# SSM block and windowed attention block, each with a squared-ReLU MLP

A Trainium2 kernel in Tile, and a series of changes to it. Each change is traced through the code, then its result is given.

The residual stream lives in eight SBUF tiles tagged `x0` to `x7`, in pool `g` with one slot per tag, and the work is a list of jobs whose `mid` prepares operands and whose `mm` issues matmuls. Each MLP up-projection is built from seven products of half-size operands, every operand split into a high and a low float32r part, with partial sums in the PSUM pools `A` and `q`. For the MLP after attention, `square` transposes four residual tiles into one PSUM bank and ScalarE writes the sum of squares into one column of `Z.sq`. `scale` adds the two halves and forms `self.rtok`, which `bcast_tok` spreads for the evacuations, while `late2` reuses the residual slots for the last operand sets. The framework tracks reads and writes of tiles and emits the semaphores, and a new tile of a tag with one slot waits until every accessor of the old one is done.

## The kernel

This version passes the check below. Parts that the changes do not touch are left out, as marked.

~~~python
import math
from contextlib import ExitStack
import numpy as np
from concourse import mybir
import concourse.bass as bass
F=mybir.dt.float32; R=mybir.dt.float32r; I32=mybir.dt.int32
AF=mybir.ActivationFunctionType; OP=mybir.AluOpType
P=128; D=1024; NT=1056; NB=352; NH=528; KT=8; DFF=4096; EPS=1e-6
G=64; LC=8; NCH=128
SLOT=2176
TOK=[128*j for j in range(8)]+[NT-P]
NEG=-1e30
SLOPES=[float(2.0**(-8.0*(h+1)/16)) for h in range(16)]
def host_consts():
    p=np.arange(128)
    c=np.zeros((128,128+16+128+2+4+8),np.float32)
    c[:,:128]=np.eye(128)
    c[:,128:144]=(p[:,None]%16==np.arange(16)[None])
    c[0,144:144+64]=1; c[1,144+64:144+128]=1
    c[:,272]=p<64; c[:,273]=p>=64
    hq=p%32
    for v in range(4): c[:,274+v]=np.where(hq<16,np.array(SLOPES,np.float32)[4*v+np.minimum(hq,15)//4],1.0)
# ... lines 23 to 40 left out
class Core:
    def __init__(self, ctx, tc, I, consts):
        self.tc=tc; self.nc=nc=tc.nc; self.ctx=ctx; self.I=I
        g=self.g=ctx.enter_context(tc.tile_pool(name="g",bufs=1))
        self.pools=ExitStack(); ctx.enter_context(self.pools)
        self.dp=ctx.enter_context(tc.tile_pool(name="dp",bufs=1,space=bass.MemoryType.DRAM))
        ctx.enter_context(tc.manual_schedule())
        self.x=[g.tile([P,NT],F,name=f"x{i}",tag=f"x{i}") for i in range(KT)]
        self.nsm=0
        self.small=g.tile([P,248],F,name="small")
        self.C=consts
        self.cst=g.tile([P,286],F,name="cst"); nc.sync.dma_start(self.cst,consts['cst'])
# ... lines 53 to 58 left out
        self.gcol=g.tile([P,48],F,name="gcol")
        self.ex=g.tile([P,1216],F,name="ex"); self.ex2=g.tile([P,256],F,name="ex2")
        self.accs=g.tile([P,2*NT],F,name="accs"); self.acc=self.accs[:,0:NT]; self.sqx=self.accs[:,NT:2*NT]
        self.new_rt()
        self.cs=g.tile([P,32],F,name="cs")
# ... lines 64 to 72 left out
    def psum(self, **tags):
        self.pools.close()
        self.pp={t:self.pools.enter_context(self.tc.tile_pool(name="ps_"+t,bufs=n,space=bass.MemoryType.PSUM,reuse_waits="tile")) for t,n in tags.items()}
    auxtag="aux"
    def bank(self, tag=None):
        tag=tag or self.auxtag
        return self.pp[tag].tile([P,512],F,name="b_"+tag,tag="b_"+tag)
    def slot(self, i, dt=F, shape=(P,SLOT)):
        return self.g.tile(list(shape),dt,name=f"S{i}",tag=f"S{i}")
    def wt(self, i, dt=F, shape=(P,1024)):
        return self.g.tile(list(shape),dt,name=f"W{i}",tag=f"W{i}")
    def hl(self, i):
        return self.slot(i,R,(P,2,NT))
    def new_rt(self):
        self.rt=self.g.tile([P,2464],F,name="rt",tag="rt")
        self.rbc=self.rt[:,0:NT]; self.tqa=self.rt[:,NT:2464]
        self.tq=[self.tqa[:,i*NB:(i+1)*NB] for i in range(4)]
    def sm(self,n):
        a=self.small[:,self.nsm:self.nsm+n]; self.nsm+=n; assert self.nsm<=248; return a
    def load(self, i, ap, kt, m):
        t=self.wt(i,F,(P,kt,m))
        self.nc.sync.dma_start(t,ap)
        return t
    def split(self, i, raw, gam=None, eng=None):
# ... lines 97 to 106 left out
        return hi,lo
    def prep(self, jobs):
        raws={}; ws={}; wid={}; lru=[0,1,2]
        at={}
        for i,j in enumerate(jobs):
            if j.get('w') is None: continue
            c=j.get('wid',lru[0]); lru.remove(c); lru.append(c); wid[i]=c
            at.setdefault(i-j.get('la',3),[]).append((0,i))
            at.setdefault(i-j.get('sa',2),[]).append((1,i))
        def loads(k):
            for o,i in at.get(k,[]):
                if o==0: raws[i]=self.load(wid[i],*jobs[i]['w'])
        def splits(k):
            for o,i in at.get(k,[]):
                if o==1: ws[i]=self.split(wid[i],raws.pop(i),jobs[i].get('gam'),jobs[i].get('eng'))
        return jobs,ws,loads,splits
# ... lines 123 to 133 left out
    def acc_tile(self):
        return [self.bank("acc") for _ in range(3)]
# ... lines 136 to 154 left out
    def nb(self,ap,i): return ap[:,i*NB:(i+1)*NB]
    def tmp(self):
        t=self.tq[self.ntq%4]; self.ntq+=1; return t
# ... lines 158 to 161 left out
    def xpart(self, x, t, gam, p, eng=None):
        nc=self.nc
        if gam is None:
            if p==0: nc.scalar.copy(t[:,0,:],x)
            else: (eng or nc.vector).tensor_tensor(t[:,1,:],x,t[:,0,:].bitcast(F),op=OP.subtract)
        else:
            if p==0: nc.scalar.mul(t[:,0,:],x,gam)
            else: nc.vector.scalar_tensor_tensor(t[:,1,:],x,gam,t[:,0,:].bitcast(F),op0=OP.mult,op1=OP.subtract)
    def xsq(self, x, first, tmp=None):
        nc=self.nc; tmp=self.sqx if tmp is None else tmp
        if first: nc.scalar.square(self.acc,x)
        else:
            nc.scalar.square(tmp,x)
            nc.vector.tensor_tensor(self.acc,self.acc,tmp,op=OP.add)
    def rms_tok(self):
        nc=self.nc
        ps=self.bank()
        for j in range(9):
            nc.tensor.matmul(ps[:,j:j+1],self.acc[:,TOK[j]:TOK[j]+P],self.ones,start=True,stop=True)
        return self.rstd(ps)
    def rstd(self, ps):
        nc=self.nc; r=self.rtok
        nc.vector.tensor_scalar(r,ps[:,:9],1.0/D,EPS,op0=OP.mult,op1=OP.add)
        nc.gpsimd.tensor_tensor(r,r,self.mhalf[:,:9],op=OP.pow)
        return r
    def bcast_tok(self, r, dst):
        nc=self.nc
        for j0,n in ((0,4),(4,4),(8,1)):
            ps=self.bank()
            for j in range(j0,j0+n):
                nc.tensor.transpose(ps[:,(j-j0)*P:(j-j0+1)*P],r[:,j:j+1].to_broadcast([P,P]),self.ident)
            if n>1: nc.scalar.copy(dst[:,j0*P:(j0+n)*P],ps)
            else: nc.scalar.copy(dst[:,1024:1056],ps[:,96:128])
    def s_ops(self, gam, xd, B):
        nc=self.nc; V=nc.vector; A=nc.scalar; mult,add,sub=OP.mult,OP.add,OP.subtract
        op=[{} for _ in range(4)]; Z=lambda:None
        lo=lambda m: self.x[m][:,0:NH]; up=lambda m: self.x[m][:,NH:NT]
        sc={}
        def two(i):
            t=self.slot(i,R); return [t[:,1088*u:1088*u+NT].rearrange("p (a n) -> p a n",a=2) for u in range(2)]
        def xt(m): return self.g.tile([P,2,NH],R,name=f"xo{m}",tag=f"x{m}")
        def hi(j,n,dst,src,g=None):
            op[j][n]=dst
            if g is None: A.copy(dst[:,0],src)
            else: A.mul(dst[:,0],src,g)
            def low():
                if g is None: V.tensor_tensor(dst[:,1],src,dst[:,0].bitcast(F),op=sub)
                else: V.scalar_tensor_tensor(dst[:,1],src,g,dst[:,0].bitcast(F),op0=mult,op1=sub)
            return low
        ga=lambda j: gam[:,2*j:2*j+1]; gb=lambda j: gam[:,2*j+1:2*j+2]
        stt=V.scalar_tensor_tensor
        def diff(j): V.tensor_tensor(sc[j][0],up(2*j),lo(2*j),op=sub)
        def gx(j): A.mul(sc[j][1],up(2*j+1),gb(j))
        def s2(j): stt(sc[j][2],sc[j][0],ga(j),sc[j][1],op0=mult,op1=sub)
        def s4(j): stt(sc[j][0],lo(2*j+1),gb(j),sc[j][2],op0=mult,op1=add)
        def s3(j): stt(sc[j][2],up(2*j),ga(j),sc[j][1],op0=mult,op1=sub)
        def own(j):
            l=[hi(j,'3',xt(2*j+1),sc[j][1]),hi(j,'4',xt(2*j),sc[j][0])]
            for f in l: f()
        def full(j,t12,b,t3):
            diff(j); l5=hi(j,'5',t12[1],sc[j][0],ga(j)); gx(j); l1=hi(j,'1',b[0],lo(2*j),ga(j))
            s2(j); l5(); l6=hi(j,'6',t12[0],sc[j][2]); l2=hi(j,'2',b[1],lo(2*j+1),gb(j))
            l1(); s4(j); l6(); l2(); s3(j); l7=hi(j,'7',t3,sc[j][2]); own(j); l7()
        def ready(m):
            self.xsq(self.x[m],m==0)
            nc.sync.dma_start(xd[m],self.x[m])
            if m==1:
                Z.e=self.g.tile([P,592],F,name="exb",tag="exb")[:,0:NH]
                for j in range(4): sc[j]=[self.ex[:,0:NH],self.ex[:,NH:2*NH],Z.e]
                Z.h=two(12); full(0,two(10),two(B[0]),Z.h[0])
            if m==3: full(1,two(11),two(B[1]),Z.h[1])
        def free(k):
            if k==0:
                t=two(8); diff(2); l5=hi(2,'5',t[1],sc[2][0],ga(2)); gx(2); s2(2); l5(); l6=hi(2,'6',t[0],Z.e); s4(2); l6(); s3(2)
            if k==1:
                t=two(B[2]); l=[hi(2,'1',t[0],lo(4),ga(2)),hi(2,'2',t[1],lo(5),gb(2))]
                for f in l: f()
                own(2)
            if k==2: Z.b=two(B[3]); hi(3,'1',Z.b[0],lo(6),ga(3))()
            if k==3: Z.h=two(1); hi(2,'7',Z.h[0],Z.e)()
            if k==4: Z.t=two(3); diff(3); hi(3,'5',Z.t[1],sc[3][0],ga(3))()
        def late(n):
            if n==0: l2=hi(3,'2',Z.b[1],lo(7),gb(3)); gx(3); s2(3); l6=hi(3,'6',Z.t[0],Z.e); l2(); s4(3); l6()
            if n==1: s3(3); own(3); hi(3,'7',Z.h[1],Z.e)()
        def part(m,a,b,p):
            if (m,'b') not in sc:
                if m//2 not in sc: sc[m//2]=two(B[m//2])
                sc[m,'b']=op[m//2]['12'[m%2]]=sc[m//2][m%2]
            self.xpart(self.x[m][:,a:b],sc[m,'b'][:,:,a:b],gam[:,m:m+1],p)
        def begin(E):
            Z.e=self.g.tile([P,592],F,name="exb",tag="exb")[:,0:NH]
            Z.t=[two(i) for i in (7,9,10,11)]; Z.h=two(12)+two(8)
            w=self.wt(1); a,b=E
            for j,l in enumerate(((self.acc[:,0:NH],self.acc[:,NH:NT],w[:,0:NH]),(self.ex[:,0:NH],self.ex[:,NH:2*NH],Z.e),
                (a[:,0:NH],a[:,NH:NT],b[:,0:NH]),(b[:,NH:NT],b[:,1088:1088+NH],b[:,1088+NH:1088+NT]))): sc[j]=list(l)
            Z.todo=[]; Z.l={}; Z.sq=self.sm(18)
        def ready2(m):
            self.nc.sync.dma_start(xd[m],self.x[m])
            part(m,512,NH,0)
            j=m//2
            if m%2: gx(j); diff(j); l5=hi(j,'5',Z.t[j][1],sc[j][0],ga(j))
            part(m,512,NH,1)
            for _ in range(2-m%2): Z.todo and Z.todo.pop(0)()
            for i in {4:(0,1),5:(2,3,4),6:(5,6),7:(7,8)}.get(m,()): square(i)
            if m%2:
                l=[]
                def a(): s2(j); l.append(hi(j,'6',Z.t[j][0],sc[j][2]))
                Z.todo+=[a,l5,lambda: l[0]()]
        def square(i):
            f,j=divmod(i,9)
            pb=self.bank(("pt","sc")[i%2] if f==0 else "aux")
            for k in range(4): nc.tensor.transpose(pb[:,P*k:P*k+P],self.x[4*f+k][:,TOK[j]:TOK[j]+P],self.ident)
            A.activation(pb,pb,AF.Square,accum_out=Z.sq[:,i:i+1])
        def late2(n):
            if n<4: s4(n); s3(n); Z.l[n]=[hi(n,'4',Z.o(2*n),sc[n][0]),hi(n,'7',Z.h[n],sc[n][2]),hi(n,'3',Z.o(2*n+1),sc[n][1])]
            else:
                for j in range(4): Z.l[j][n-4]()
        def scale(): V.tensor_tensor(self.rtok,Z.sq[:,0:9],Z.sq[:,9:18],op=add); self.rstd(self.rtok)
        Z.scale=scale; Z.o=xt; Z.part=part; Z.begin=begin; Z.ready=ready2; Z.square=square; Z.late=late2
        return op,ready,free,late,Z
    def mlp_s(self, w_up, w_down, sops, xd, final, EV, OD, TAG, WID, R3, att=False):
        nc=self.nc; V=nc.vector; A=nc.scalar; T=nc.tensor; jobs=[]; Z=lambda:None
        op,ready,free,late=sops[:4]
        hd=self.dp.tile([32,P,NT],F,name="hd")
        wv=w_up.rearrange("(j a k) m -> a k j m",a=2,k=P)
        raw={}; sets={}; S={}
        def load(p):
            ts=[self.wt(0,F,(P,4,256)),self.wt(2,F,(P,4,256))] if p%2==0 else [self.wt(1,F,(P,4,256)),Z.E[0].rearrange("p (j m) -> p j m",j=4)]
            for a in range(2): nc.sync.dma_start(ts[a],wv[a][:,:,256*p:256*p+256])
            raw[p]=ts
        ORD0='1256473'; ORD='1265743'
        def prep(p,n,later=False):
            r1,r2=raw[p]; i=(ORD if p else ORD0).index(n)
            w=self.wt(TAG[i],R,(P,2,4,P)) if i!=2 else Z.w6
            a11,a21,a12,a22=r1[:,:,0:P],r1[:,:,P:256],r2[:,:,0:P],r2[:,:,P:256]
            if n in '56' and (p,1) not in S:
                S[p,1]=Z.s[0]; V.tensor_tensor(Z.s[0],a21,a22,op=OP.add)
            if n=='1': src=a11
            if n=='2': src=a12
            if n=='4': src=a22
            if n=='5': src=Z.s[0]
            if n=='6': src=Z.s[1]; V.tensor_tensor(src,a11,Z.s[0],op=OP.subtract)
            if n=='7': src=Z.s[2]; V.tensor_tensor(src,a21,a11,op=OP.subtract)
            if n=='3': src=Z.s[3]; V.tensor_tensor(src,a12,Z.s[1],op=OP.add)
            A.copy(w[:,0],src)
            sets[p,n]=w
            low=lambda: V.tensor_tensor(w[:,1],src,w[:,0].bitcast(F),op=OP.subtract)
            if later: return low
            low()
        def prod(p,n,js,bank,start,stop,mid=None):
            w=sets[p,n]
            for j in js:
                if mid: mid(j)
                o=op[j][n]
                for part,q in ((0,0),(1,0),(0,1)):
                    for h in range(2):
                        T.matmul(bank[:,h,0:264],w[:,q,j,:],o[:,part,264*h:264*h+264],start=start and j==js[0] and part==0 and q==0,stop=stop and j==js[-1] and q==1,skip_group_check=True)
        v2=lambda ap: ap.rearrange("p (h n) -> p h n",h=2)
        ns=[0,0]
        def tot(a,bank):
            s=self.tqa[:,NH*(ns[0]%2):NH*(ns[0]%2)+NH]; ns[0]+=1
            V.tensor_tensor(v2(s),v2(a),bank[:,:,0:264],op=OP.add); return s
        def emit(s,p,i,h):
            V.scalar_tensor_tensor(s,s,0.0,self.rbc[:,NH*h:NH*h+NH],op0=OP.max,op1=OP.mult)
            q=Z.st[ns[1]%4]; ns[1]+=1
            A.square(q,s); nc.sync.dma_start(hd[2*p+i][:,NH*h:NH*h+NH],q)
        c1,u2,u3=self.sqx[:,0:NH],self.sqx[:,NH:NT],self.ex[:,0:NH]
        def room(k):
            if k==5: t=self.slot(R3[0]); Z.E=[t[:,0:1024],t[:,1088:2112]]; Z.f=[t]
            if k==6: Z.w6=self.slot(R3[1],R)[:,0:1024].rearrange("p (a j m) -> p a j m",a=2,j=4)
            if k==7:
                t=self.slot(R3[2]); Z.E+=[t[:,0:1024]]; Z.f+=[t]
                if att: sops[4].begin(Z.f)
                Z.st=[t[:,1088+NH*i:1088+NH*i+NH] for i in range(2)]+[self.ex[:,NH:2*NH],sops[4].e]
            if k in (5,7): Z.s=[e[:,512*i:512*i+512].rearrange("p (j m) -> p j m",j=4) for e in Z.E[1:3] for i in range(2)]
            if k==6 and not att: prep(0,'5')
        def pair(p):
            b={}
            def q(n): b[n]=self.pp["q"].tile([P,2,512],F,name="b_q",tag="b_q"); return b[n]
            def slot(n):
                def mm(_):
                    if n=='1':
                        b['A']=self.pp["A"].tile([P,2,512],F,name="b_A",tag="b_A")
                        def m1(j):
                            for i in range(3 if j else 0): sops[4].square(6+3*j+i)
                        prod(p,'1',range(4),b['A'],True,True,m1 if p==0 and att else None)
                        return lambda: A.copy(v2(c1),b['A'][:,:,0:264])
                    if n=='2':
                        prod(p,'2',range(4),q('2'),True,True)
                        return lambda: emit(tot(c1,b['2']),p,0,0)
                    if n=='2a': prod(p,'2',range(3),q('2'),True,True)
                    if n=='2b':
                        if att: prod(p,'2',range(4),q('2'),True,True,lambda j: None)
                        else: prod(p,'2',(3,),b['2'],False,True)
                        def f(): b['s']=tot(c1,b['2'])
                        return f
                    if n=='5': prod(p,'5',range(4),q('5'),True,True,(lambda j: self.rms_tok() if j==0 else None) if p==0 and not att else None)
                    if n=='4a': prod(p,'4',(0,1),q('4'),True,True)
                    if n=='4b':
                        prod(p,'4',(2,3),b['4'],False,True)
                        def f():
                            emit(b['s'],p,0,0); emit(b['s2'],p,1,1); emit(tot(u3,b['4']),p,1,0)
                        return f
                    if n=='4':
                        prod(p,'4',range(4),q('4'),True,True)
                        return lambda: emit(tot(u3,b['4']),p,1,0)
                    if n=='6':
                        prod(p,'6',range(4),b['A'],False,True)
                        return lambda: A.copy(v2(u2),b['A'][:,:,0:264])
                    if n=='7':
                        prod(p,'7',range(4),b['A'],False,True,(lambda j: self.bcast_tok(self.rtok,self.rbc) if j==2 else None) if p==0 else None)
                        def f():
                            A.copy(v2(u3),b['A'][:,:,0:264])
                            b['s2']=tot(u3,b['5'])
                            if p: emit(b['s2'],p,1,1)
                        return f
                    if n=='3':
                        prod(p,'3',range(4),b['5'],False,True)
                        return lambda: emit(tot(u2,b['5']),p,0,1)
                return mm
            if p==0 and att:
                Y=sops[4]; l2=Y.late
                def m0():
                    self.psum(aux=2,q=2,A=1)
                    while Y.todo: Y.todo.pop(0)()
                    l=[prep(0,n,True) for n in '56']
                    for f in l: f()
                def m2(): l2(2); l2(3); f=prep(0,'4',True); l2(4); f()
                def m3():
                    l2(5); f=prep(0,'7',True); Y.scale(); f()
                def m4(): f=prep(0,'3',True); l2(6); f(); load(1)
                mids=[m0,lambda: (l2(0),l2(1)),m2,m3,m4,lambda: None,lambda: prep(1,'1'),lambda: prep(1,'2')]
                return [dict(mm=slot(n),mid=f) for n,f in zip(('1','2b','5','6','4a','7','4b','3'),mids)]
            if p==0:
                mids=[lambda: (self.psum(aux=2,q=2,A=1),late(0),load(1)),lambda: prep(0,'6'),None,lambda: prep(0,'4'),lambda: late(1),
                    lambda: prep(0,'7'),lambda: prep(0,'3'),lambda: prep(1,'1'),lambda: prep(1,'2')]
                return [dict(mm=slot(n),**({'mid':f} if f else {})) for n,f in zip(('1','2a','5','2b','6','4a','7','4b','3'),mids)]
            def mid(i):
                def f():
                    if i==1 and p<15: load(p+1)
                    if i==2 and p==15: hload(0)
                    if i>4 and p==15: hsplit(0,2*i-10); hsplit(0,2*i-9)
                    if i<5: prep(p,ORD[i+2])
                    elif p<15: prep(p+1,ORD[i-5])
                return f
            return [dict(mm=slot(n),mid=mid(i)) for i,n in enumerate(ORD)]
        hs={}
        def hload(e):
            hs[e]=[self.hl(i) for i in (OD if e%2 else EV)]
            for k in range(4): nc.sync.dma_start(hs[e][k][:,1,:].bitcast(F),hd[4*e+k])
        def xload(m):
            self.x[m]=self.g.tile([P,NT],F,name=f"x{m}",tag=f"x{m}"); nc.sync.dma_start(self.x[m],xd[m])
        def hsplit(e,k):
            t=hs[e][k]; r=t[:,1,:].bitcast(F)
            A.copy(t[:,0,:],r); V.tensor_tensor(t[:,1,:],r,t[:,0,:].bitcast(F),op=OP.subtract)
        def down(e,mp):
            def mm(w):
                pss=[self.acc_tile(),self.acc_tile()]
                if e==0 and mp==0: pss.reverse()
                def ev(j):
                    m=2*mp+j
                    for nb in range(3):
                        xn=self.nb(self.x[m],nb)
                        V.tensor_tensor(xn,xn,pss[j][nb][:,:NB],op=OP.add)
                    if e==7: final(m)
                self.mm_tile(pss[0],w[0],w[1],0,hs[e])
                ev(0)
                (self.mm_last if e==7 and mp==3 else self.mm_tile)(pss[1],w[0],w[1],P,hs[e])
                return lambda: ev(1)
            def mid():
                if e==0 and mp==0:
                    self.psum(aux=2,acc=6)
                    for m in range(8): xload(m)
                if mp==(e==0) and e<7: hload(e+1)
                if mp>1 and e<7: hsplit(e+1,2*mp-4); hsplit(e+1,2*mp-3)
            d=dict(w=(w_down[e*512:(e+1)*512,mp*256:(mp+1)*256].rearrange("(k p) m -> p k m",p=P),4,256),mm=mm,mid=mid)
            if e==0 and mp<3: d['la'],d['sa']=((7,3),(7,1),(3,1))[mp]; d['wid']=WID[mp]
            return d
        for p in range(16): jobs+=pair(p)
        for e in range(8):
            for mp in range(4): jobs.append(down(e,mp))
        return jobs,dict(load=lambda: load(0),prep=lambda i=None: [prep(0,n) for n in ('12' if i is None else '12'[i])],free=lambda k: (free(k),room(k)),room=room)
    def ssm(self, out_p, out_s, early):
        nc=self.nc; I=self.I; V=nc.vector; A=nc.scalar; PL=nc.gpsimd; T=nc.tensor
        self.psum(aux=8)
        S=self.Ss=[self.slot(i) for i in range(13)]; W=[self.wt(i) for i in range(9)]; X=self.x; ident=self.ident
        mult,add,sub=OP.mult,OP.add,OP.subtract
        x_t=[s[:,0:2048].rearrange("p (r d) -> p r d",r=2) for s in S[9:13]]
        def pc(t,a,n): return t[:,a:a+n]
        v3=lambda ap,g: ap.rearrange("p (g n) -> p g n",g=g)
        E_=[pc(S[i],0,1024).rearrange("p (c g k) -> p c g k",c=2,g=4) for i in (0,1)]
        U_=[v3(pc(S[i],1024,1152),8) for i in (0,1)]
        PT_=[v3(pc(S[i],0,1024),8) for i in (2,3)]
        Q_=[pc(S[i],1024,1152).rearrange("p (c g t e) -> p c g t e",c=2,g=4,t=9) for i in (2,3)]
        T_=[[W[0][:,0:848],W[6][:,0:848]],[S[i][:,0:848] for i in (4,5)]]
        H_=pc(S[4],1024,1096).rearrange("p (c g k) -> p c g k",c=2,g=4)
# ... lines 458 to 462 left out
        P_=pc(S[8],1024,1024).rearrange("p (c g t e) -> p c g t e",c=2,g=4,t=8)
# ... lines 464 to 540 left out
        MAG=12582912.0
        def vexp(dst,src,n,t):
            k=t[:,0:n]; r=t[:,n:2*n]; q=t[:,2*n:3*n]; kf=t[:,3*n:4*n]; ki=kf.bitcast(I32)
            cf=[1/5040.,1/720.,1/120.,1/24.,1/6.,0.5,1.0]
# ... lines 545 to 629 left out
        def xs_row(i):
            for r in range(8):
                A.mul(xsb[i][:,:,16*r:16*r+16],xst[i][:,r,:].rearrange("p (g c) -> p g c",g=8),pc(W[3],800+r,1))
# ... lines 633 to 656 left out
        kdd=self.dp.tile([8,16,1920],F,name="kdd")
        sh=[P,4,8,16]; sh7=[P,4,7,16]
        sp={}; cb=[None]
        def bank_c(): cb[0]=self.pp["c"].tile([P,512],F,name="b_c",tag="b_c")
        def bank_s(ft):
            sp[ft]=self.pp["s"].tile([P,2,512],F,name="b_s",tag="b_s"); return sp[ft]
        def gsl(ft): return slice(4*ft,4*ft+4)
        def s1_u(ft):
            for r in range(8):
                A.mul(uf[:,:,r,:],x_t[(7-r)//2][:,(7-r)%2,ft*128:ft*128+128].rearrange("p (g c) -> p g c",g=8),rp[:,7-r:8-r])
# ... lines 667 to 683 left out
        def s1_e(ft,eng=PL,t=None):
            gs=gsl(ft); t=[a[:,0:448].rearrange("p (g t e) -> p g t e",g=4,t=7) for a in t or pt]
            E=E_[ft%2]
# ... lines 687 to 707 left out
        def s1_U(ft):
            U=U_[ft%2]
# ... lines 710 to 733 left out
        def s1_PT(ft):
            PT=PT_[ft%2]
# ... lines 736 to 742 left out
        def s2_S(ft):
            PT=PT_[ft%2]; U=U_[ft%2]
# ... lines 745 to 755 left out
        def s2_rot(ft,part):
            E=E_[ft%2]; Er,Ei=E[:,0],E[:,1]; tt=V.tensor_tensor
# ... lines 758 to 772 left out
        def s2_h(ft):
            for c in range(2):
                A.copy(H_[:,c,:,0:8],h0[:,c,:,gsl(ft)].rearrange("p b g -> p g b"))
# ... lines 776 to 812 left out
        def split_z(n,eng=None):
            for k in range(len(zl),n): zl.append(self.xsplit(X[k],self.ZO[k],eng=eng))
        self.psum(aux=3,s=2,c=1)
        s1_e(0); s1_p0(); s1_u(0); xs_row(0); s1_U(0); s1_PT(0); s1_q(0); s1_p(1); xs_row(1)
        for i in range(-1,7):
# ... lines 818 to 820 left out
            K=lambda: s1_K(i+1) if ok(i+1) else None
# ... lines 822 to 841 left out
        def rest(): s3_zT(7); split_z(8); splits(-1)
# ... lines 843 to 862 left out
    ZO=[8,0,2,1,3,5,4,6]
# ... lines 864 to 867 left out
            def go(n):
                self.mm_tile(ps,wt()[0],wt()[1],0,self.zs,kts=range(done[0],n),K=8); done[0]=n
# ... lines 870 to 872 left out
        def pre():
            for q in range(4): nc.sync.dma_start(xs[8*q:8*q+8,:],I['x_sample'][:,3-q,:])
# ... lines 875 to 889 left out
            def mm(wt):
                if i==15: pg=self.acc_tile()
                ps=self.g0 if i==0 else self.acc_tile() if i!=14 else None
                def mid(k):
                    if i==0 and k==4: rest()
                    if i==0 and k==6: states()
                    if i in(1,3):
                        for u in range(3*k//2,3*(k+1)//2): resid(4*(i//3)+u//3,u%3)
                if i==14: last['w']=wt; return None
                if i==15:
                    wg=last['w']
                    for k in range(9):
                        if k<8: self.mm_tile(pg,wg[0],wg[1],0,self.zs,kts=(k,),K=8)
                        if k==7:
                            for nb in range(3): nc.scalar.activation(self.nb(self.rbc,nb),pg[nb][:,:NB],AF.Sigmoid)
                        if k:
                            self.mm_tile(ps,wt[0],wt[1],0,self.zs,kts=(k-1,),K=8)
                            last['free'](k-1)
                else: self.mm_tile(ps,wt[0],wt[1],0,self.zs,mid=mid,kts=None if i else range(3,8),K=8)
                def evac():
                    if gate:
                        for nb in range(3): nc.scalar.activation(self.nb(self.rbc,nb),ps[nb][:,:NB],AF.Sigmoid)
                    else:
                        for nb in range(3):
                            t=self.tmp(); xn=self.nb(self.x[m],nb)
                            nc.vector.tensor_tensor(t,ps[nb][:,:NB],self.nb(self.rbc,nb),op=OP.mult)
                            nc.vector.tensor_tensor(xn,xn,t,op=OP.add)
                        final(m)
                return evac
# ... lines 919 to 926 left out
    def kvq(self, X, qs, vs, out):
# ... lines 928 to 933 left out
        pend=[]
        def norm(dst,g,sq):
            def ms():
                pb=self.bank()
# ... lines 938 to 946 left out
            def spread():
                A.copy(self.scb.rearrange("p j (h n) -> p (j h) n",h=2),s18.unsqueeze(2).to_broadcast([P,18,64]))
# ... lines 949 to 959 left out
        def norm_row(dst,g):
            if not sc:
                t=self.slot(qs[3],R)
                sc['hi']=t[:,0:NT]; sc['lo']=t[:,NT:2*NT]; sc['b']=self.g.tile([P,592],R,name="exb",tag="exb")[:,0:P]
# ... lines 964 to 966 left out
            def lo(i):
                V.tensor_tensor(self.nb(sc['lo'],i),self.tq[i],self.nb(sc['hi'],i).bitcast(F),op=OP.subtract)
            def sq():
                for i in range(3):
                    d=self.nb(dst(),i)
# ... lines 972 to 974 left out
            def a(i):
                pb=pbs[i]=self.bank()[:,:NB]; r=rs[i%2]; u=us[i]
                T.matmul(pb,sc['b'],self.nb(sc['hi'],i),start=True,stop=False)
                T.matmul(pb,sc['b'],self.nb(sc['lo'],i),start=False,stop=True)
                A.activation(r,pb,AF.Ln,scale=1.0/64,bias=self.epsc)
                A.activation(r,r,AF.Exp,scale=-0.5)
                A.square(u,r)
# ... lines 982 to 986 left out
            def c(i):
                d=self.nb(dst(),i); V.scalar_tensor_tensor(d,d,g,us[i],op0=OP.mult,op1=OP.mult)
            def both(*l):
                def go():
                    for f,i in l: f(i)
# ... lines 992 to 994 left out
        k0=[]
        def tile(dst,g,w,gam,kt=None,old=False,last=False):
            def mm(wt):
                ps=self.acc_tile()
                def mid(k):
                    if kt==1:
                        if k==1: self.rms_tok()
                        if k==4: self.bcast_tok(self.rtok,self.rbc)
                    if k>3 and nrm: nrm.pop(0)()
                    if last and self.early and k: self.early.pop(0)()
                self.mm_tile(ps,wt[0],wt[1],0,X,mid=mid)
                def evac_n():
                    rest=nrm[:] if kt is None else []
                    if rest: nrm.clear()
                    for nb in range(3): V.tensor_tensor(self.nb(dst(),nb),ps[nb][:,:NB],self.nb(self.rbc,nb),op=OP.mult)
                    for f in rest: f()
                    nrm.extend(norm_row(dst,g))
                    if kt!=1: nrm.pop(0)()
                def evac():
                    while nrm: nrm.pop(0)()
                    for nb in range(3): A.copy(self.nb(dst(),nb),ps[nb][:,:NB])
                    pend.extend(norm(dst,g,(lambda: self.sq7) if last else (lambda: self.tqa[:,0:NT])))
                if kt==0: A.preload_act_table_set('natural_log_exp_and_others'); k0.append(evac_n); return None
                if kt==1: k0.pop()()
                return evac if old else evac_n
            return dict(w=(w.rearrange("(k p) m -> p k m",p=P),8,P),mm=mm,gam=gam)
        vps=[]
        def vjob(h):
            def mm(wt):
                vps.append(wt)
                if h==0: return None
                ob=[]
                self.v=self.slot(vs)[:,0:2048].rearrange("p (b d) -> p b d",b=8)
                def ev(j):
                    o=ob[j//2][:,(j%2)*256:(j%2)*256+256]
                    A.mul(self.v[:,j,:] if j<8 else self.vw,o,self.rtok[:,j:j+1])
                for j in range(9):
                    if j%2==0: ob.append(self.bank("acc"))
                    o=ob[-1][:,(j%2)*256:(j%2)*256+256]
                    for k in range(8):
                        x=X[k]; hi,lo=vps[k//4]
                        xh=x[:,0,TOK[j]:TOK[j]+P]; xl=x[:,1,TOK[j]:TOK[j]+P]
                        T.matmul(o,xh,hi[:,k%4,:],start=k==0,stop=False)
                        T.matmul(o,xh,lo[:,k%4,:],start=False,stop=False)
                        T.matmul(o,xl,hi[:,k%4,:],start=False,stop=k==7)
                    if j and nrm: nrm.pop(0)()
                    if j%2==0 and j>1: ev(j-2); ev(j-1)
                def evac():
                    ev(8)
                    nc.sync.dma_start(out['v_p'][0].rearrange("p h d -> p (h d)"),self.v[:,7,:])
                    for q in range(4):
                        nc.sync.dma_start(out['v_s'][:,124+3-q].rearrange("b h d -> b (h d)"),self.vw[96+8*q:104+8*q,:])
                return evac
            return dict(w=(I['w_kv'][512*h:512*h+512,256:512].rearrange("(k p) m -> p k m",p=P),4,256),mm=mm,gam=gkv[:,4*h:4*h+4])
        def q(m):
            if self.q[m] is None:
                t=self.slot(qs[m//2])
                self.q[m]=t[:,0:NT]; self.q[m+1]=t[:,NT:2*NT]
            return self.q[m]
        jobs=[tile(lambda t=t: self.kf[t],self.gqk[:,1:2],I['w_kv'][:,128*t:128*t+128],gkv,kt=t) for t in range(2)]
        jobs+=[vjob(0),vjob(1)]
        nv=len(jobs)+1
        jobs+=[tile(lambda m=m: q(m),self.gqk[:,0:1],I['w_q'][0][:,128*m:128*m+128],gq,old=m>5,last=m==7) for m in range(8)]
        jobs[nv]['sa']=1
        return jobs
    def attn(self, X, out, final, Y):
        nc=self.nc; I=self.I; V=nc.vector; A=nc.scalar; T=nc.tensor; PL=nc.gpsimd
        mult,add,sub=OP.mult,OP.add,OP.subtract
        ident=self.ident; dma=nc.sync.dma_start
        Z=lambda:None
        CH=((0,2),(2,4),(4,6),(6,8))
        def setup():
            f32=lambda ap: ap.bitcast(F)
            Z.ex=self.g.tile([P,592],F,name="exb",tag="exb"); Z.nd=Z.ex[:,0:256]
# ... lines 1069 to 1076 left out
        def setup2():
# ... lines 1078 to 1083 left out
            t=self.wt(8)
            Z.PTn=t[96:128,0:256]; Z.xt=t[:,512:512+288]
            Z.Kc=self.ex[:,0:1024].rearrange("p (b n) -> p b n",b=8)
            Z.ns=self.ex[:,1024:1216]
# ... lines 1088 to 1091 left out
        def krow(v): return slice(64*(v%2),64*(v%2)+64)
# ... lines 1093 to 1096 left out
        def build_q(v,hf,i,eng=PL):
            d=Z.Q[hf]; q=self.q[2*v+i][:,512*hf:512*hf+512]
            A.copy(d[0:64,2*i],q[0:64]); A.copy(d[64:128,2*i+1],q[64:128])
            eng.tensor_tensor(d[64:128,2*i],q[0:64],d[0:64,2*i].bitcast(F),op=sub)
            eng.tensor_tensor(d[0:64,2*i+1],q[64:128],d[64:128,2*i+1].bitcast(F),op=sub)
        def build_bias(v):
            for h in range(4): A.mul(Z.bias[:,h,:],Z.nd,SLOPES[4*v+h])
        live={}
        def scores(s,tag="sc"):
            v,b=divmod(s,8); k0=0 if b else 128; S=Z.S[s%2]; mx,nm,den,rd=st[s%2]
            V.tensor_copy(S[:,:,256],self.sink[:,4*v:4*v+4])
            bs=[self.bank(tag) for _ in range(2)]
            q=Z.Q[b//4]; qc=slice(128*(b%4),128*(b%4)+128); kc=slice(128*(b-1)+k0,128*b+128)
            for h in range(4):
                o=bs[h//2][:,(h%2)*256+k0:(h%2)*256+256]
                for p in range(2):
                    T.matmul(o,q[:,h,qc],Z.K[v%2][:,p,kc],start=p==0,stop=p==1)
            for h in range(4):
                V.tensor_tensor_reduce(S[:,h,k0:256],bs[h//2][:,(h%2)*256+k0:(h%2)*256+256],Z.bias[:,h,k0:256],1.0,-3e38,OP.add,OP.max,mx[:,h:h+1])
            V.scalar_tensor_tensor(nm,mx,-1.0,self.nsink[:,4*v:4*v+4],op0=mult,op1=OP.min)
            live[s]=(S,k0,den,rd,nm)
# ... lines 1118 to 1126 left out
        def trans(s):
            S,k0,*_=live.pop(s)
            for kb in range(k0//128,2):
                pb=self.bank("pt")
                for h in range(4):
                    T.transpose(pb[:,128*h:128*h+128],S[:,h,128*kb:128*kb+128],ident)
# ... lines 1133 to 1144 left out
        def split_o(s):
            v,b=divmod(s,8)
            if Z.oh is None: Z.oh=self.g.tile([P,2,2,2,288],R,name="oh",tag="rt")
# ... lines 1148 to 1154 left out
        def oproj(v,c,m):
# ... lines 1156 to 1158 left out
            for k in range(2):
                for part,wt in ((0,hi),(1,hi),(0,lo)):
                    T.matmul(pb[:,:n],wt[:,k,c0:c0+P],o[:,part,k,:],start=k==0 and part==0 and wt is hi,stop=k==1 and wt is lo)
            return pb
        def xadd(c,m,pb,two):
            n=256 if c<3 else 288
            xn=self.x[m][:,256*c:256*c+n]
            if two:
                A.copy(Z.xt[:,:n],pb[:,:n])
                PL.tensor_tensor(xn,xn,Z.xt[:,:n],op=add)
            else: V.tensor_tensor(xn,xn,pb[:,:n],op=add)
        def s_load(v):
            nc.sync.dma_start(Z.Kn,I['cache_k'][:,:,v,:].rearrange("b p d -> p b d"))
            nc.sync.dma_start(Z.Vc,I['cache_v'][:,:,v,:].rearrange("b p d -> p b d"))
        def s_k(v,h):
            r=krow(v)
            if True:
                pb=self.bank("pt")
                for i in range(4): T.transpose(pb[0:64,128*i:128*i+128],Z.Kn[:,4*h+i,:],ident)
                A.copy(Z.Kc[r,4*h:4*h+4,:],pb[0:64].rearrange("p (b n) -> p b n",b=4))
# ... lines 1179 to 1207 left out
        def s_trans(v):
            S=Z.Ss; pb=self.bank("acc")
# ... lines 1210 to 1214 left out
        def s_pv(v):
            pb=self.bank("acc")
            T.matmul(pb[0:64,0:128],self.vw[96:128,64*v:64*v+64],Z.PTn.rearrange("p (b n) -> p b n",b=8)[:,:,0:16],start=True,stop=False)
            for b in range(8):
                T.matmul(pb[0:64,16*b:16*b+16],Z.Vc[:,b,:],Z.PTs[:,32*b:32*b+16],start=False,stop=b==7)
            for r in range(2):
                for k in range(2):
# ... lines 1222 to 1248 left out
        def w_load(v):
            for h in range(2):
                raws[h]=self.load(h,I['w_o'][0][256*v:256*v+256,512*h:512*h+512].rearrange("(k p) m -> p k m",p=P),2,512)
        def outs(n,last=False):
            for i in range(min(n,len(todo))):
                v,c,m=todo.pop(0)
                pend.append((c,m,oproj(v,c,m),m%4==1 and not last))
        def adds():
            while pend: xadd(*pend.pop(0))
# ... lines 1258 to 1304 left out
        def ajob(i):
            def mm(w):
                if i==0:
                    self.psum(sc=2,pt=2,pv=1,acc=3); self.auxtag="acc"
                    start()
                for s in range(4*i,4*i+4): step(s)
                return None
            return dict(mm=mm)
        def tail(w):
            n=len(todo)-8
            for i in range(n): outs(1,True); adds()
            for m in range(4): final(4+m,256,512,1)
            for k in (5,6,7): Y.f['room'](k)
            Y.f['load']()
            for m in range(9):
                if m<8: outs(1,True); adds()
                if m<8: Y.ready(m)
                if m in (3,4): Y.f['prep'](m-3)
            self.auxtag="aux"; self.new_rt()
            return None
        return [ajob(i) for i in range(8)]+[dict(mm=tail)]
    def y_out(self, slots, y_p, y_s):
        nc=self.nc; self.late=[]; n=[0]; bufs=[]
        yp=y_p[0].rearrange("(b p) d -> p b d",p=P); ys=y_s.rearrange("b q d -> q b d")
        def part(m,i):
            c=slice(m*P,m*P+P)
            def go():
                if not bufs: bufs.extend(self.slot(k) for k in slots)
                pb=self.bank(); o=bufs[n[0]%len(bufs)]; n[0]+=1
                if i<2:
                    for j in range(4):
                        nc.tensor.transpose(pb[:,j*P:j*P+P],self.x[m][:,(4*i+j)*P:(4*i+j+1)*P],self.ident)
                    nc.scalar.copy(o[:,0:512],pb)
                    nc.sync.dma_start(yp[:,4*i:4*i+4,c],o[:,0:512].rearrange("p (b n) -> p b n",b=4))
                else:
                    nc.tensor.transpose(pb[0:32,0:P],self.x[m][:,1024:1056],self.ident)
                    nc.scalar.copy(o[0:32,0:P],pb[0:32,0:P])
                    for q in range(4): nc.sync.dma_start(ys[3-q][:,c],o[8*q:8*q+8,0:P])
            return go
        def final(m):
            self.late.extend(part(m,i) for i in range(3))
        return final
def yoco_kernel(tc, I, C, out):
    with ExitStack() as ctx:
        c=Core(ctx,tc,I,C)
        g=c.gcol; st=[]
        XS=[7,9,10,11,12,8,0,2]; H=[1,3,5,4,6]
        xd=c.dp.tile([8,P,NT],F,name="xd")
        B=(7,9,0,2); OD=(1,3,5,4)
        so=c.s_ops(g[:,16:24],xd,B); last={}
        jobs=c.glu(I['ssm_w_glu'][0],so[1],None,lambda: st[1][0](),lambda: st[1][1](),last)
        X1=[None]*8
        def x1(m):
            X1[m]=c.xsplit(c.x[m],XS[m]); c.xsq(c.x[m],m==0)
        up,f=c.mlp_s(I['w_up'][0],I['w_down'][0],so,xd,x1,B,OD,(3,6,None,5,8,4,7),(0,2,1),(5,4,6)); jobs+=up; last.update(f)
        jobs+=c.kvq(X1,H[:4],H[4],out)
        xd1=c.dp.tile([8,P,NT],F,name="xd1")
        so1=c.s_ops(g[:,40:48],xd1,OD)
        up,so1[4].f=c.mlp_s(I['w_up'][1],I['w_down'][1],so1,xd1,c.y_out((8,10,11,12),out['y_p'],out['y_s']),OD,B,(5,8,None,3,6,4,7),(2,0,1),(0,2,6),True)
        jobs+=c.attn(XS,out,so1[4].part,so1[4])
        st.append(c.prep(jobs+up))
        def early():
            _,ws,loads,splits=st[0]
            f=[]
            def first(n):
                if not f: f.append(c.glu_first(lambda: ws[0]))
                f[0](n)
            return first,loads,splits
        st.append(c.ssm([out['re_p'],out['im_p']],[out['re_s'],out['im_s']],early))
        c.run(st[0])
        while c.late: c.late.pop(0)()
_INS=['x_prompt','x_sample','state_ssm_re','state_ssm_im','cache_k','cache_v','norm_mix','norm_ffn','ssm_a_re','ssm_a_im','ssm_log_dt',
      'ssm_b_re','ssm_b_im','ssm_c_re','ssm_c_im','ssm_d','ssm_w_glu','kv_norm','w_kv','k_norm','w_q','q_norm','attn_sinks','w_o','w_up','w_down']
_OUTS=[('y_p',(1,1024,1024)),('y_s',(8,4,1024)),('re_p',(1,1,64,64)),('im_p',(1,1,64,64)),('k_p',(1,128,4,64)),('v_p',(1,128,4,64)),
       ('re_s',(1,8,64,64)),('im_s',(1,8,64,64)),('k_s',(8,128,4,64)),('v_s',(8,128,4,64))]
def kernel(**inputs):
    import concourse.bacc as _bacc
    import concourse.tile as _tile
    from concourse.bass_utils import run_bass_kernel_spmd as _run
    nc=_bacc.Bacc("TRN2", target_bir_lowering=False, num_devices=1)
    arrays,I,C,out={},{},{},{}
    for name in _INS:
        a=np.ascontiguousarray(inputs[name])
        arrays[f"in_{name}_dram"]=a
        I[name]=nc.dram_tensor(f"in_{name}_dram",a.shape,mybir.dt.from_np(a.dtype),kind="ExternalInput").ap()
    for name,a in host_consts().items():
        arrays[f"const_{name}_dram"]=a
        C[name]=nc.dram_tensor(f"const_{name}_dram",a.shape,F,kind="ExternalInput").ap()
    for name,shape in _OUTS:
        out[name]=nc.dram_tensor(f"out_{name}_dram",shape,F,kind="ExternalOutput").ap()
# ... lines 1395 to 1399 left out
~~~

## The check

Each version is built for the chip and then run in the instruction-level simulator with its race detector on. The run must end, and the outputs must be finite and agree with the reference within bounds. A version can fail by a data race (a PSUM bank conflict among them), a semaphore race, a deadlock, NaN or inf, wrong values, a read of memory that it has not written, or a refusal by the build. The simulator fills memory that was never written with NaN and refuses most reads of bytes that still belong to an earlier tile. Tile gives a tile its slot at its first write; tiles of one tag take their slots in the order in which the code first writes them, while other ready work may be reordered; a deadlock over slots is found when the kernel is built.

## Change 1, to the kernel above

~~~diff
--- before.py
+++ after.py
@@ -262,14 +262,14 @@
             if m%2: gx(j); diff(j); l5=hi(j,'5',Z.t[j][1],sc[j][0],ga(j))
             part(m,512,NH,1)
             for _ in range(2-m%2): Z.todo and Z.todo.pop(0)()
-            for i in {4:(0,1),5:(2,3,4),6:(5,6),7:(7,8)}.get(m,()): square(i)
+            for i in {4:(0,),5:(1,2),6:(3,),7:(4,5)}.get(m,()): square(i)
             if m%2:
                 l=[]
                 def a(): s2(j); l.append(hi(j,'6',Z.t[j][0],sc[j][2]))
                 Z.todo+=[a,l5,lambda: l[0]()]
         def square(i):
             f,j=divmod(i,9)
-            pb=self.bank(("pt","sc")[i%2] if f==0 else "aux")
+            pb=self.bank(("pt","sc")[i%2] if i<6 else "aux")
             for k in range(4): nc.tensor.transpose(pb[:,P*k:P*k+P],self.x[4*f+k][:,TOK[j]:TOK[j]+P],self.ident)
             A.activation(pb,pb,AF.Square,accum_out=Z.sq[:,i:i+1])
         def late2(n):
@@ -351,7 +351,7 @@
                         return lambda: emit(tot(c1,b['2']),p,0,0)
                     if n=='2a': prod(p,'2',range(3),q('2'),True,True)
                     if n=='2b':
-                        if att: prod(p,'2',range(4),q('2'),True,True,lambda j: None)
+                        if att: prod(p,'2',range(4),q('2'),True,True,lambda j: [sops[4].square(i) for i in (11+2*j,12+2*j)[:2-j//3]])
                         else: prod(p,'2',(3,),b['2'],False,True)
                         def f(): b['s']=tot(c1,b['2'])
                         return f
@@ -440,7 +440,7 @@
         for p in range(16): jobs+=pair(p)
         for e in range(8):
             for mp in range(4): jobs.append(down(e,mp))
-        return jobs,dict(load=lambda: load(0),prep=lambda i=None: [prep(0,n) for n in ('12' if i is None else '12'[i])],free=lambda k: (free(k),room(k)),room=room)
+        return jobs,dict(load=lambda: load(0),prep=lambda i=None: [prep(0,n,i is not None) for n in ('12' if i is None else '12'[i])],free=lambda k: (free(k),room(k)),room=room)
     def ssm(self, out_p, out_s, early):
         nc=self.nc; I=self.I; V=nc.vector; A=nc.scalar; PL=nc.gpsimd; T=nc.tensor
         self.psum(aux=8)
@@ -1104,7 +1104,7 @@
         live={}
         def scores(s,tag="sc"):
             v,b=divmod(s,8); k0=0 if b else 128; S=Z.S[s%2]; mx,nm,den,rd=st[s%2]
-            V.tensor_copy(S[:,:,256],self.sink[:,4*v:4*v+4])
+            A.copy(S[:,:,256],self.sink[:,4*v:4*v+4])
             bs=[self.bank(tag) for _ in range(2)]
             q=Z.Q[b//4]; qc=slice(128*(b%4),128*(b%4)+128); kc=slice(128*(b-1)+k0,128*b+128)
             for h in range(4):
@@ -1318,8 +1318,9 @@
             Y.f['load']()
             for m in range(9):
                 if m<8: outs(1,True); adds()
+                if m in (4,5): low()
                 if m<8: Y.ready(m)
-                if m in (3,4): Y.f['prep'](m-3)
+                if m in (3,4): low=Y.f['prep'](m-3)[0]
             self.auxtag="aux"; self.new_rt()
             return None
         return [ajob(i) for i in range(8)]+[dict(mm=tail)]
~~~

The change reduces the `square` calls in `ready2`, adds `square` calls to product `'2b'`, selects the `square` bank by `i<6`, defers `low` for the first two weight sets in `tail`, and copies the sink column on the scalar engine. Two things are to be checked: whether every column of `Z.sq` is written before `scale` reads it, and whether each deferred `low` runs while its raw weights are intact.

`begin` sets `Z.sq=self.sm(18)`, a fresh piece of `self.small`, since `sm` only advances `self.nsm`. The printed writer is `square(i)`, one column per call through `accum_out=Z.sq[:,i:i+1]`. The table in `ready2` now yields 0, then 1 and 2, then 3, then 4 and 5. `m1` in product `'1'` is untouched: `6+3*j+i` gives 9 to 17 for `j` from 1 to 3, and `range(3 if j else 0)` is empty at `j` 0. Product `'2b'` names 11 to 17 a second time. No call names 6, 7 or 8. `scale` reads `Z.sq[:,0:9]`, so three of its nine columns were never written. The simulator fills memory that was never written with NaN, so no sums of squares stand there.

Each deferred `low` reads `src` in a raw tile of `load(0)`, tag `W0` or `W2`. It runs one trip after its `prep`, at `m` 4 and 5, and the next load into those tags is `load(2)` in pair 1. The raw weights are intact; the read in `scale` is what breaks.

Verdict: it reads memory that it has not written, or goes out of bounds.

Result: the version read memory that it had not written, or went out of bounds.

~~~text
RuntimeError: Attempt to read data for sbuf tensor small_70 (id: 14) accessed memory that's partially uninitialized
~~~

## Change 2, to the kernel above

~~~diff
--- before.py
+++ after.py
@@ -262,7 +262,6 @@
             if m%2: gx(j); diff(j); l5=hi(j,'5',Z.t[j][1],sc[j][0],ga(j))
             part(m,512,NH,1)
             for _ in range(2-m%2): Z.todo and Z.todo.pop(0)()
-            for i in {4:(0,1),5:(2,3,4),6:(5,6),7:(7,8)}.get(m,()): square(i)
             if m%2:
                 l=[]
                 def a(): s2(j); l.append(hi(j,'6',Z.t[j][0],sc[j][2]))
@@ -272,12 +271,13 @@
             pb=self.bank(("pt","sc")[i%2] if f==0 else "aux")
             for k in range(4): nc.tensor.transpose(pb[:,P*k:P*k+P],self.x[4*f+k][:,TOK[j]:TOK[j]+P],self.ident)
             A.activation(pb,pb,AF.Square,accum_out=Z.sq[:,i:i+1])
+            if i==17:
+                V.tensor_tensor(self.rtok,Z.sq[:,0:9],Z.sq[:,9:18],op=add); self.rstd(self.rtok)
         def late2(n):
             if n<4: s4(n); s3(n); Z.l[n]=[hi(n,'4',Z.o(2*n),sc[n][0]),hi(n,'7',Z.h[n],sc[n][2]),hi(n,'3',Z.o(2*n+1),sc[n][1])]
             else:
                 for j in range(4): Z.l[j][n-4]()
-        def scale(): V.tensor_tensor(self.rtok,Z.sq[:,0:9],Z.sq[:,9:18],op=add); self.rstd(self.rtok)
-        Z.scale=scale; Z.o=xt; Z.part=part; Z.begin=begin; Z.ready=ready2; Z.square=square; Z.late=late2
+        Z.o=xt; Z.part=part; Z.begin=begin; Z.ready=ready2; Z.square=square; Z.late=late2
         return op,ready,free,late,Z
     def mlp_s(self, w_up, w_down, sops, xd, final, EV, OD, TAG, WID, R3, att=False):
         nc=self.nc; V=nc.vector; A=nc.scalar; T=nc.tensor; jobs=[]; Z=lambda:None
@@ -290,7 +290,7 @@
             for a in range(2): nc.sync.dma_start(ts[a],wv[a][:,:,256*p:256*p+256])
             raw[p]=ts
         ORD0='1256473'; ORD='1265743'
-        def prep(p,n,later=False):
+        def prep(p,n):
             r1,r2=raw[p]; i=(ORD if p else ORD0).index(n)
             w=self.wt(TAG[i],R,(P,2,4,P)) if i!=2 else Z.w6
             a11,a21,a12,a22=r1[:,:,0:P],r1[:,:,P:256],r2[:,:,0:P],r2[:,:,P:256]
@@ -304,10 +304,8 @@
             if n=='7': src=Z.s[2]; V.tensor_tensor(src,a21,a11,op=OP.subtract)
             if n=='3': src=Z.s[3]; V.tensor_tensor(src,a12,Z.s[1],op=OP.add)
             A.copy(w[:,0],src)
+            V.tensor_tensor(w[:,1],src,w[:,0].bitcast(F),op=OP.subtract)
             sets[p,n]=w
-            low=lambda: V.tensor_tensor(w[:,1],src,w[:,0].bitcast(F),op=OP.subtract)
-            if later: return low
-            low()
         def prod(p,n,js,bank,start,stop,mid=None):
             w=sets[p,n]
             for j in js:
@@ -342,20 +340,18 @@
                 def mm(_):
                     if n=='1':
                         b['A']=self.pp["A"].tile([P,2,512],F,name="b_A",tag="b_A")
-                        def m1(j):
-                            for i in range(3 if j else 0): sops[4].square(6+3*j+i)
-                        prod(p,'1',range(4),b['A'],True,True,m1 if p==0 and att else None)
+                        prod(p,'1',range(4),b['A'],True,True)
                         return lambda: A.copy(v2(c1),b['A'][:,:,0:264])
                     if n=='2':
                         prod(p,'2',range(4),q('2'),True,True)
                         return lambda: emit(tot(c1,b['2']),p,0,0)
                     if n=='2a': prod(p,'2',range(3),q('2'),True,True)
                     if n=='2b':
-                        if att: prod(p,'2',range(4),q('2'),True,True,lambda j: None)
+                        if att: prod(p,'2',range(4),q('2'),True,True,lambda j: sops[4].square(9+j))
                         else: prod(p,'2',(3,),b['2'],False,True)
                         def f(): b['s']=tot(c1,b['2'])
                         return f
-                    if n=='5': prod(p,'5',range(4),q('5'),True,True,(lambda j: self.rms_tok() if j==0 else None) if p==0 and not att else None)
+                    if n=='5': prod(p,'5',range(4),q('5'),True,True,(lambda j: sops[4].square(13+j) if att else self.rms_tok() if j==0 else None) if p==0 else None)
                     if n=='4a': prod(p,'4',(0,1),q('4'),True,True)
                     if n=='4b':
                         prod(p,'4',(2,3),b['4'],False,True)
@@ -366,7 +362,7 @@
                         prod(p,'4',range(4),q('4'),True,True)
                         return lambda: emit(tot(u3,b['4']),p,1,0)
                     if n=='6':
-                        prod(p,'6',range(4),b['A'],False,True)
+                        prod(p,'6',range(4),b['A'],False,True,(lambda j: sops[4].square(17) if j==0 else None) if p==0 and att else None)
                         return lambda: A.copy(v2(u2),b['A'][:,:,0:264])
                     if n=='7':
                         prod(p,'7',range(4),b['A'],False,True,(lambda j: self.bcast_tok(self.rtok,self.rbc) if j==2 else None) if p==0 else None)
@@ -384,13 +380,10 @@
                 def m0():
                     self.psum(aux=2,q=2,A=1)
                     while Y.todo: Y.todo.pop(0)()
-                    l=[prep(0,n,True) for n in '56']
-                    for f in l: f()
-                def m2(): l2(2); l2(3); f=prep(0,'4',True); l2(4); f()
-                def m3():
-                    l2(5); f=prep(0,'7',True); Y.scale(); f()
-                def m4(): f=prep(0,'3',True); l2(6); f(); load(1)
-                mids=[m0,lambda: (l2(0),l2(1)),m2,m3,m4,lambda: None,lambda: prep(1,'1'),lambda: prep(1,'2')]
+                    prep(0,'5')
+                mids=[m0,lambda: (prep(0,'6'),l2(0),l2(1)),lambda: (l2(2),l2(3),l2(4),prep(0,'4')),lambda: (l2(5),prep(0,'7')),
+                    lambda: (l2(6),load(1),prep(0,'3')),None,lambda: prep(1,'1'),lambda: prep(1,'2')]
+                mids[5]=lambda: None
                 return [dict(mm=slot(n),mid=f) for n,f in zip(('1','2b','5','6','4a','7','4b','3'),mids)]
             if p==0:
                 mids=[lambda: (self.psum(aux=2,q=2,A=1),late(0),load(1)),lambda: prep(0,'6'),None,lambda: prep(0,'4'),lambda: late(1),
@@ -440,7 +433,7 @@
         for p in range(16): jobs+=pair(p)
         for e in range(8):
             for mp in range(4): jobs.append(down(e,mp))
-        return jobs,dict(load=lambda: load(0),prep=lambda i=None: [prep(0,n) for n in ('12' if i is None else '12'[i])],free=lambda k: (free(k),room(k)),room=room)
+        return jobs,dict(load=lambda: load(0),prep=lambda: (prep(0,'1'),prep(0,'2')),free=lambda k: (free(k),room(k)),room=room)
     def ssm(self, out_p, out_s, early):
         nc=self.nc; I=self.I; V=nc.vector; A=nc.scalar; PL=nc.gpsimd; T=nc.tensor
         self.psum(aux=8)
@@ -1318,8 +1311,10 @@
             Y.f['load']()
             for m in range(9):
                 if m<8: outs(1,True); adds()
+                if m==4:
+                    for i in range(9): Y.square(i)
                 if m<8: Y.ready(m)
-                if m in (3,4): Y.f['prep'](m-3)
+                if m==6: Y.f['prep']()
             self.auxtag="aux"; self.new_rt()
             return None
         return [ajob(i) for i in range(8)]+[dict(mm=tail)]
~~~

The change moves `square` calls out of `ready2` and product `'1'` into `tail` and products `'2b'`, `'5'` and `'6'`, folds `scale` into `square(17)`, and undoes the deferred `low` in `prep`. Two things are to be checked: whether every `square` reads `self.x` before `late2` writes the `xt` tiles of the same tags, and whether `self.rtok` is complete before `bcast_tok` reads it.

A job's `mid` runs between the previous `mm` and its own: `m0` opens the pool `A` that product `'1'` takes, while `tail` before it still uses `pt` and `sc`. So `'2b'` issues squares 9 to 12, then `lambda: (l2(2),l2(3),l2(4),prep(0,'4'))` runs, then `'5'` issues 13 to 16 and `'6'` issues 17. In `l2(2)`, `hi(n,'4',Z.o(2*n),sc[n][0])` makes `A.copy(dst[:,0],src)` the first write of a new tile tagged `x4`. With `bufs=1` it needs the old `x4` released, yet squares 13 to 17 still transpose from it.

Squares 13 and 14 take both `aux` banks. Under `tc.manual_schedule()` their `A.activation` stands behind that copy on ACT, whose queue the Trainium skill's PSUM page calls strict FIFO. Square 15 finds no bank, TensorE stops, the old `x4` keeps its pending readers, and the copy never starts. The circle is closed.

`square(17)` emits the sum for `self.rtok` in `'6'`, and `bcast_tok` reads it in `'7'`, two jobs later; that place is ordered.

Verdict: it deadlocks.

Result: the version deadlocked.

~~~text
DeadlockException: Deadlock detected!
Tile W1_15343 (needed by I-15344, InstDMACopy from kernel.py::290) is waiting for a slot of tag 'W1' (without tag= or offset=, a tile's tag is its name) of pool 'g' (bufs=1); all of that tag's slots are held by W1_14935.
Tile xo4_15229 (needed by I-15230, InstTensorCopy from kernel.py::205) is waiting for a slot of tag 'x4' of pool 'g' (bufs=1); all of that tag's slots are held by x4_7375.
Tile b_aux_15273 (needed by I-15274, InstMatmult from kernel.py::272) is waiting for a slot of tag 'b_aux' (without tag= or offset=, a tile's tag is its name) of pool 'ps_aux' (bufs=2); all of that tag's slots are held by b_aux_15249, b_aux_15261.
If the tiles on a line above must be live at the same time, raise bufs= for their tag or give some of them another tag.
[cut]
~~~

## Change 3, to the kernel above

~~~diff
--- before.py
+++ after.py
@@ -262,14 +262,14 @@
             if m%2: gx(j); diff(j); l5=hi(j,'5',Z.t[j][1],sc[j][0],ga(j))
             part(m,512,NH,1)
             for _ in range(2-m%2): Z.todo and Z.todo.pop(0)()
-            for i in {4:(0,1),5:(2,3,4),6:(5,6),7:(7,8)}.get(m,()): square(i)
+            for i in {4:(0,),5:(1,2),6:(3,),7:(4,5)}.get(m,()): square(i)
             if m%2:
                 l=[]
                 def a(): s2(j); l.append(hi(j,'6',Z.t[j][0],sc[j][2]))
                 Z.todo+=[a,l5,lambda: l[0]()]
         def square(i):
             f,j=divmod(i,9)
-            pb=self.bank(("pt","sc")[i%2] if f==0 else "aux")
+            pb=self.bank(("pt","sc")[i%2] if i<6 else "aux")
             for k in range(4): nc.tensor.transpose(pb[:,P*k:P*k+P],self.x[4*f+k][:,TOK[j]:TOK[j]+P],self.ident)
             A.activation(pb,pb,AF.Square,accum_out=Z.sq[:,i:i+1])
         def late2(n):
@@ -343,7 +343,7 @@
                     if n=='1':
                         b['A']=self.pp["A"].tile([P,2,512],F,name="b_A",tag="b_A")
                         def m1(j):
-                            for i in range(3 if j else 0): sops[4].square(6+3*j+i)
+                            if j: sops[4].square(5+j)
                         prod(p,'1',range(4),b['A'],True,True,m1 if p==0 and att else None)
                         return lambda: A.copy(v2(c1),b['A'][:,:,0:264])
                     if n=='2':
@@ -351,11 +351,11 @@
                         return lambda: emit(tot(c1,b['2']),p,0,0)
                     if n=='2a': prod(p,'2',range(3),q('2'),True,True)
                     if n=='2b':
-                        if att: prod(p,'2',range(4),q('2'),True,True,lambda j: None)
+                        if att: prod(p,'2',range(4),q('2'),True,True,lambda j: sops[4].square(9+j))
                         else: prod(p,'2',(3,),b['2'],False,True)
                         def f(): b['s']=tot(c1,b['2'])
                         return f
-                    if n=='5': prod(p,'5',range(4),q('5'),True,True,(lambda j: self.rms_tok() if j==0 else None) if p==0 and not att else None)
+                    if n=='5': prod(p,'5',range(4),q('5'),True,True,(lambda j: [sops[4].square(i) for i in (13+j,17)[:1+(j==3)]] if att else self.rms_tok() if j==0 else None) if p==0 else None)
                     if n=='4a': prod(p,'4',(0,1),q('4'),True,True)
                     if n=='4b':
                         prod(p,'4',(2,3),b['4'],False,True)
@@ -440,7 +440,7 @@
         for p in range(16): jobs+=pair(p)
         for e in range(8):
             for mp in range(4): jobs.append(down(e,mp))
-        return jobs,dict(load=lambda: load(0),prep=lambda i=None: [prep(0,n) for n in ('12' if i is None else '12'[i])],free=lambda k: (free(k),room(k)),room=room)
+        return jobs,dict(load=lambda: load(0),prep=lambda i=None: [prep(0,n,i is not None) for n in ('12' if i is None else '12'[i])],free=lambda k: (free(k),room(k)),room=room)
     def ssm(self, out_p, out_s, early):
         nc=self.nc; I=self.I; V=nc.vector; A=nc.scalar; PL=nc.gpsimd; T=nc.tensor
         self.psum(aux=8)
@@ -1104,7 +1104,7 @@
         live={}
         def scores(s,tag="sc"):
             v,b=divmod(s,8); k0=0 if b else 128; S=Z.S[s%2]; mx,nm,den,rd=st[s%2]
-            V.tensor_copy(S[:,:,256],self.sink[:,4*v:4*v+4])
+            A.copy(S[:,:,256],self.sink[:,4*v:4*v+4])
             bs=[self.bank(tag) for _ in range(2)]
             q=Z.Q[b//4]; qc=slice(128*(b%4),128*(b%4)+128); kc=slice(128*(b-1)+k0,128*b+128)
             for h in range(4):
@@ -1318,8 +1318,9 @@
             Y.f['load']()
             for m in range(9):
                 if m<8: outs(1,True); adds()
+                if m in (4,5): low()
                 if m<8: Y.ready(m)
-                if m in (3,4): Y.f['prep'](m-3)
+                if m in (3,4): low=Y.f['prep'](m-3)[0]
             self.auxtag="aux"; self.new_rt()
             return None
         return [ajob(i) for i in range(8)]+[dict(mm=tail)]
~~~

The change spreads the `square` calls over `ready2` and products `'1'`, `'2b'` and `'5'`, selects their bank by `i<6`, defers `low` in `tail`, and copies the sink column on the scalar engine. Two things are to be checked: whether all of `Z.sq` is written before `scale` reads it, and whether each `square` reads its `self.x` tiles before `late2` writes new tiles under their tags.

`ready2` issues squares 0 to 5, `'1'` issues 6 to 8 through `5+j`, `'2b'` issues 9 to 12, and `'5'` issues 13 to 16 plus 17 at `j` 3. That is 6+3+4+5, all eighteen columns. `Y.scale()` stands in `m3`, the `mid` of `'6'`, behind all of them in the code, so no column is missing.

`m0` opens pool `A` for the `mm` of its own job, so a `mid` precedes its `mm`, and `m2` runs ahead of `'5'`. `m2` starts with `l2(2)`, which writes `Z.o(4)`, a new tile tagged `x4` in a pool with `bufs=1`, by `A.copy(dst[:,0],src)`. That copy waits until squares 13 to 17 have transposed from the old `x4`. The pool holds `aux=2`: squares 13 and 14 fill it. Their activations free the banks, but stand behind the copy on ACT, a strict FIFO queue by the Trainium skill's PSUM page. Square 15 waits for a bank, the bank for ACT, ACT for `x4`, and `x4` for square 15.

Verdict: it deadlocks.

Result: the version deadlocked.

~~~text
DeadlockException: Deadlock detected!
Tile W1_15347 (needed by I-15348, InstDMACopy from kernel.py::290) is waiting for a slot of tag 'W1' (without tag= or offset=, a tile's tag is its name) of pool 'g' (bufs=1); all of that tag's slots are held by W1_14935.
Tile xo4_15229 (needed by I-15230, InstTensorCopy from kernel.py::205) is waiting for a slot of tag 'x4' of pool 'g' (bufs=1); all of that tag's slots are held by x4_7375.
Tile b_aux_15273 (needed by I-15274, InstMatmult from kernel.py::273) is waiting for a slot of tag 'b_aux' (without tag= or offset=, a tile's tag is its name) of pool 'ps_aux' (bufs=2); all of that tag's slots are held by b_aux_15249, b_aux_15261.
If the tiles on a line above must be live at the same time, raise bufs= for their tag or give some of them another tag.
[cut]
~~~

## Change 4, to the kernel above

This one passes the check and is taken as given; later changes start from it.

~~~diff
--- before.py
+++ after.py
@@ -351,7 +351,7 @@
                         return lambda: emit(tot(c1,b['2']),p,0,0)
                     if n=='2a': prod(p,'2',range(3),q('2'),True,True)
                     if n=='2b':
-                        if att: prod(p,'2',range(4),q('2'),True,True,lambda j: None)
+                        if att: prod(p,'2',range(4),q('2'),True,True)
                         else: prod(p,'2',(3,),b['2'],False,True)
                         def f(): b['s']=tot(c1,b['2'])
                         return f
~~~

## Change 5, on top of change 4

~~~diff
--- before.py
+++ after.py
@@ -262,14 +262,14 @@
             if m%2: gx(j); diff(j); l5=hi(j,'5',Z.t[j][1],sc[j][0],ga(j))
             part(m,512,NH,1)
             for _ in range(2-m%2): Z.todo and Z.todo.pop(0)()
-            for i in {4:(0,1),5:(2,3,4),6:(5,6),7:(7,8)}.get(m,()): square(i)
+            for i in {4:(0,),5:(1,2),6:(3,),7:(4,5)}.get(m,()): square(i)
             if m%2:
                 l=[]
                 def a(): s2(j); l.append(hi(j,'6',Z.t[j][0],sc[j][2]))
                 Z.todo+=[a,l5,lambda: l[0]()]
         def square(i):
             f,j=divmod(i,9)
-            pb=self.bank(("pt","sc")[i%2] if f==0 else "aux")
+            pb=self.bank(("pt","sc")[i%2] if i<6 else "aux")
             for k in range(4): nc.tensor.transpose(pb[:,P*k:P*k+P],self.x[4*f+k][:,TOK[j]:TOK[j]+P],self.ident)
             A.activation(pb,pb,AF.Square,accum_out=Z.sq[:,i:i+1])
         def late2(n):
@@ -343,7 +343,7 @@
                     if n=='1':
                         b['A']=self.pp["A"].tile([P,2,512],F,name="b_A",tag="b_A")
                         def m1(j):
-                            for i in range(3 if j else 0): sops[4].square(6+3*j+i)
+                            for i in ((6,),(7,8),(9,),(10,))[j]: sops[4].square(i)
                         prod(p,'1',range(4),b['A'],True,True,m1 if p==0 and att else None)
                         return lambda: A.copy(v2(c1),b['A'][:,:,0:264])
                     if n=='2':
@@ -351,7 +351,7 @@
                         return lambda: emit(tot(c1,b['2']),p,0,0)
                     if n=='2a': prod(p,'2',range(3),q('2'),True,True)
                     if n=='2b':
-                        if att: prod(p,'2',range(4),q('2'),True,True)
+                        if att: prod(p,'2',range(4),q('2'),True,True,lambda j: [sops[4].square(i) for i in (11+2*j,12+2*j)[:2-j//3]])
                         else: prod(p,'2',(3,),b['2'],False,True)
                         def f(): b['s']=tot(c1,b['2'])
                         return f
@@ -440,7 +440,7 @@
         for p in range(16): jobs+=pair(p)
         for e in range(8):
             for mp in range(4): jobs.append(down(e,mp))
-        return jobs,dict(load=lambda: load(0),prep=lambda i=None: [prep(0,n) for n in ('12' if i is None else '12'[i])],free=lambda k: (free(k),room(k)),room=room)
+        return jobs,dict(load=lambda: load(0),prep=lambda i=None: [prep(0,n,i is not None) for n in ('12' if i is None else '12'[i])],free=lambda k: (free(k),room(k)),room=room)
     def ssm(self, out_p, out_s, early):
         nc=self.nc; I=self.I; V=nc.vector; A=nc.scalar; PL=nc.gpsimd; T=nc.tensor
         self.psum(aux=8)
@@ -1104,7 +1104,7 @@
         live={}
         def scores(s,tag="sc"):
             v,b=divmod(s,8); k0=0 if b else 128; S=Z.S[s%2]; mx,nm,den,rd=st[s%2]
-            V.tensor_copy(S[:,:,256],self.sink[:,4*v:4*v+4])
+            A.copy(S[:,:,256],self.sink[:,4*v:4*v+4])
             bs=[self.bank(tag) for _ in range(2)]
             q=Z.Q[b//4]; qc=slice(128*(b%4),128*(b%4)+128); kc=slice(128*(b-1)+k0,128*b+128)
             for h in range(4):
@@ -1318,8 +1318,9 @@
             Y.f['load']()
             for m in range(9):
                 if m<8: outs(1,True); adds()
+                if m in (4,5): low()
                 if m<8: Y.ready(m)
-                if m in (3,4): Y.f['prep'](m-3)
+                if m in (3,4): low=Y.f['prep'](m-3)[0]
             self.auxtag="aux"; self.new_rt()
             return None
         return [ajob(i) for i in range(8)]+[dict(mm=tail)]
~~~

The change redistributes the `square` calls over `ready2` and products `'1'` and `'2b'`, selects their bank by `i<6`, defers `low` in `tail`, and copies the sink column on the scalar engine. Two things are to be checked: whether each `square` reads `self.x` before `late2` writes `xt` tiles under the same tags, and whether all eighteen columns of `Z.sq` are written before `scale` reads them.

`m0` opens pool `A` for product `'1'` while `tail` before it uses `pt` and `sc`, so a `mid` runs between the previous `mm` and its own. `late2` writes tags `x0` to `x3` in the `mid` of `'2b'`, and `x4` to `x7` in `m2`, the `mid` of `'5'`. Squares 0 to 8 read the first four tiles, in `ready2` and `'1'`. Squares 9 to 17 read the other four, in `'1'` and `'2b'`. Every read is coded ahead of the write. Square 13 needs an `aux` bank that square 11's activation frees behind the `x0` to `x3` copies on ACT; among squares, those copies wait only for 0 to 8, which precede it on TensorE, so no circle forms.

The calls give 6, 5 and 7 columns, each index from 0 to 17 once. Indices below 6 find `pt` and `sc` open in `tail`; the others follow `self.psum(aux=2,q=2,A=1)`. `Y.scale()` stands in `m3`, after `'5'`, and the tracked dependence puts its VectorE read behind the ACT writes. Each deferred `low` runs in `tail` at `m` 4 or 5, ahead of product `'1'` and of `load(2)`, the next load into `W0` and `W2`. The sink copy writes the same column at the same place in the code.

Verdict: it passes the check.

Result: the version passed the check.
